# A change to a kernel

A Trainium2 kernel in raw Bass. Each change is traced through the code before it is run; then its result is given, and at the end why.

## The inputs

From the reference program:

~~~python
D_MODEL = 1024
BATCH = 1
SEQ = 512
DEPTH = 2
N_MEM = 256
EPS = 1e-6
MLA_HEADS = 8
MLA_Q_RANK = 384
MLA_KV_RANK = 256
MLA_NOPE = 64
MLA_ROPE = 32
MLA_V = 64
ROPE_BASE = 10000.0
Q_BLOCK = 128
HG_HEADS = 4
HG_KEY = 128
HG_VAL = 128
HG_CHUNK = 64
HG_KW = HG_HEADS * HG_KEY
HG_VW = HG_HEADS * HG_VAL
GM_GROUPS = 4
GM_GROUP_CH = 128
GM_CHUNK = 128
GM_WIDTH = GM_GROUPS * GM_GROUP_CH
X_HEADS = 4
X_HEAD_DIM = D_MODEL // X_HEADS
D_FF = -(-8 * D_MODEL // (3 * 256)) * 256
IN_SIZES = (MLA_Q_RANK, MLA_KV_RANK, MLA_ROPE,
            HG_KW, HG_KW, HG_VW, HG_VW,
            2 * GM_WIDTH,
            3 * D_MODEL)
IN_WIDTH = sum(IN_SIZES)
kernel_name = "hybrid_mla_hgrn2_gmlp_block"
_drawn_inputs = setup_inputs
def setup_inputs(seed: int = 0) -> dict:
    key = jax.random.key(seed)
    ks = iter(jax.random.split(key, 40))
    f32 = jnp.float32
    def w(shape, fan_in):
        return jax.random.normal(next(ks), shape, f32) * fan_in ** -0.5
    def gain(shape):
        return 1.0 + 0.05 * jax.random.normal(next(ks), shape, f32)
    L = DEPTH
    x = jax.random.normal(next(ks), (BATCH, SEQ, D_MODEL), f32)
    mem = jax.random.normal(next(ks), (BATCH, N_MEM, D_MODEL), f32)
    offset = jax.random.randint(next(ks), (BATCH, 1), 0, 1024, dtype=jnp.int32)
    positions = offset + jnp.arange(SEQ, dtype=jnp.int32)[None, :]
    return {
        "x": x, "mem": mem, "positions": positions,
        "mix_norm": gain((L, D_MODEL)),
        "w_in": w((L, D_MODEL, IN_WIDTH), D_MODEL),
        "mla_q_norm": gain((L, MLA_Q_RANK)),
        "mla_w_uq": w((L, MLA_Q_RANK, MLA_HEADS * (MLA_NOPE + MLA_ROPE)), MLA_Q_RANK),
        "mla_kv_norm": gain((L, MLA_KV_RANK)),
        "mla_w_ukv": w((L, MLA_KV_RANK, MLA_HEADS * (MLA_NOPE + MLA_V)), MLA_KV_RANK),
        "hg_lower_bounds": 0.5 * jax.random.normal(next(ks), (L, HG_KW), f32),
        "hg_head_norm": gain((L, HG_VAL)),
        "gm_ln_g": gain((L, GM_WIDTH)),
        "gm_ln_b": 0.02 * jax.random.normal(next(ks), (L, GM_WIDTH), f32),
        "gm_w_s": w((L, GM_GROUPS, GM_CHUNK, GM_CHUNK), GM_CHUNK),
        "gm_b_s": 1.0 + 0.02 * jax.random.normal(next(ks), (L, GM_GROUPS, GM_CHUNK), f32),
        "w_branch_a": w((L, MLA_HEADS * MLA_V, D_MODEL), MLA_HEADS * MLA_V),
        "w_branch_b": w((L, HG_VW, D_MODEL), HG_VW),
        "w_branch_c": w((L, GM_WIDTH, D_MODEL), GM_WIDTH),
        "w_mix_out": w((L, D_MODEL, D_MODEL), D_MODEL),
        "xa_norm": gain((L, D_MODEL)),
        "mem_norm": gain((L, D_MODEL)),
        "xa_w_q": w((L, D_MODEL, D_MODEL), D_MODEL),
        "xa_w_kv": w((L, D_MODEL, 2 * D_MODEL), D_MODEL),
        "xa_w_o": w((L, D_MODEL, D_MODEL), D_MODEL),
        "ffn_norm": gain((L, D_MODEL)),
        "ffn_w_in": w((L, D_MODEL, 2 * D_FF), D_MODEL),
        "ffn_w_out": w((L, D_FF, D_MODEL), D_FF),
        "final_norm": gain((D_MODEL,)),
    }
def setup_inputs(seed=0):
    import zlib
    import numpy as np
    out = dict(_drawn_inputs(seed))
    spreads = {}
    factors = {'mla_q_norm': 8.0,
     'mla_kv_norm': 6.441,
     'hg_lower_bounds': 12.187,
     'gm_ln_g': 3.35,
     'gm_ln_b': 8.0,
     'gm_b_s': 6.175,
     'xa_norm': 8.0,
     'mem_norm': 5.479}
    for name, (base, spread) in spreads.items():
        noise = np.random.default_rng([zlib.crc32(name.encode()), seed]).standard_normal(out[name].shape)
        drawn = base * np.exp(spread * noise) if base else spread * noise
        out[name] = __import__('jax').numpy.asarray(drawn.astype(out[name].dtype))
    for name, factor in factors.items():
        out[name] = (out[name] * factor).astype(out[name].dtype)
    return out
~~~

## The kernel

This version passes the check below. Parts that the changes do not touch are left out, as marked.

~~~python
from contextlib import ExitStack
import numpy as np
import concourse.bass as bass
from concourse import mybir
F32 = mybir.dt.float32
F32R = mybir.dt.float32r
BF16 = mybir.dt.bfloat16
I32 = mybir.dt.int32
ALU = mybir.AluOpType
ACT = mybir.ActivationFunctionType
AX = mybir.AxisListType
P = 128
DM, T, L, NM = 1024, 512, 2, 256
EPS = 1e-6
KT = DM // P
TT = T // P
QR, KVR, NOPE, ROPE, VD, HA = 384, 256, 64, 32, 64, 8
HG, CH = 4, 64
NCH = T // CH
XH, XD = 4, 256
FF = 2816
FT = FF // P
O_CQ, O_CKV = 0, QR
O_KR = O_CKV + KVR
O_HQ = O_KR + ROPE
O_HF, O_HI, O_HG = O_HQ + 512, O_HQ + 1024, O_HQ + 1536
O_GU = O_HQ + 2048
O_GV = O_GU + 512
O_GATE = O_GV + 512
NEG = -1e30
VECS = [("mix_norm", 8, L), ("final_norm", 8, 1), ("xa_norm", 8, L), ("mem_norm", 8, L), ("ffn_norm", 8, L), ("mla_q_norm", 3, L),
        ("mla_kv_norm", 2, L), ("hg_head_norm", 1, L), ("gm_ln_g", 4, L), ("gm_ln_b", 4, L),
        ("hg_lower_bounds", 4, L)]
VROW, VCUR, VN = {}, {}, {}
_r = _c = 0
for _n, _k, _l in VECS:
    VROW[_n], VCUR[_n], VN[_n] = _r, _c, _k
    _r += _k * _l
    _c += _k
VROWS, VCOLS = _r, _c
LEVELS = [32, 16, 8, 4, 2, 1]
NL = len(LEVELS)
CUM, SUF = NL, NL + 1
C_ID, C_TRI, C_IDB, C_NEGB, C_SEG = 0, P, 2 * P, 5 * P // 2, 3 * P
C_MASK = C_SEG + (NL + 2) * CH
C_FREQ = C_MASK + (NL + 1) * CH
CCOLS = C_FREQ + 2
TABLES = 4
# ... lines 49 to 68 left out
    c[:, C_FREQ + 1] = np.where(i % ROPE < half, -1.0, 1.0)
    return c
PART_OF = [(3,), (0, 1), (2,)]
PARTS = 3 * HA // 4
def part(s):
    return s // 3, PART_OF[s % 3]
def key_blocks(blocks):
    return [(kb, [i for i in blocks if i >= kb]) for kb in range(max(blocks) + 1)]
def plan():
    u = lambda name, j=0: ("u", name, j)
    p = [u("gv", 0), ("lb",), u("gv", 1), ("norm", "mix"), u("gv", 2), ("spread",), u("gv", 3), ("angle", 0), u("hf", 0), ("gm_mean",), ("gm_ws",)]
    p += [u("gu", 0), ("f_1", 0), ("gm_var",), u("gu", 1), ("gm_sum",), ("f_2", 0), u("gu", 2), ("f_3", 0), ("angle", 1), u("gu", 3), ("f_4", 0), ("angle", 2)]
    p += [("gm_mix",), u("hi", 0), ("angle", 3), u("hi", 1), ("angle", 4), u("hi", 2), ("sin",), u("hi", 3), u("hq", 0), ("hg_lf", 0), u("hg", 0)]
    for h in range(HG):
        n = h + 1
        more = n < HG
        nxt = [u("hf", n), u("hq", n), None, u("hg", n)] if more else [u("cq", 0), u("cq", 1), u("cq", 2), u("gate_b", 0)]
        p += ([("hg_lf", h)] if h else [("hg_exp", 0, 0)]) + [u("gate_c", 2 * h)]
        p += [("hg_exp", h, 0), u("y_c", 2 * h), ("hg_rs", h - 1), nxt[0]] if h else [nxt[0], u("y_c", 2 * h)]
        p += [("hg_attn", h, 0), u("gate_c", 2 * h + 1), ("hg_state", h, 0)] + ([("f_1", n)] if more else [])
        p += ([("hg_norm", h - 1)] if h else []) + [u("y_c", 2 * h + 1), ("hg_exp", h, 1), nxt[1], ("hg_out", h, 0)] + ([("f_2", n)] if more else [])
        p += ([("hg_ob", h - 1)] if h else [])
        p += [("hg_attn", h, 1)] + ([nxt[2]] if nxt[2] else []) + [("hg_state", h, 1)] + ([("f_3", n), ("f_4", n)] if more else []) + [nxt[3], ("hg_out", h, 1)]
    p += [("cq_split",), u("ckv", 0), ("norm_q",), ("hg_rs", HG - 1), u("ckv", 1), u("kr"), u("qr"), ("norm_kv",), ("hg_norm", HG - 1)]
    p += [("kr_rot",), u("qn", 0), ("rkv",), ("q_rot", 0), ("hg_ob", HG - 1), ("q_rot", 1), u("kn"), u("v"), u("qn", 1), u("gate_b", 1)]
    f = [x for h in range(8) for x in (u("y_b", h), u("gate_b", h + 2) if h < 6 else u("gate_a", h - 6))]
    for s in range(PARTS):
        now, f = (f[:3], f[3:]) if s < 4 else (f[:2], f[2:])
        p += [("mla_s", s), now[0]] + ([("mla_v", s - 1)] if s else []) + [("mla_n", s)] + now[1:] + [("mla_t", s)]
    p += [("begin", "y_a", 0), ("mla_v", PARTS - 1), ("begin", "y_a", 1)]
    for j in range(8):
        p += ([u("gate_a", j)] if j > 1 else []) + ([("mem_1",)] if j == 4 else [("mem",)] if j == 6 else []) + [u("y_a", j)]
    p += [u("xk", 0), u("xk", 1)] + [u("mix", j) for j in range(8)]
    p += [u("xk", 2), u("xk", 3), u("xq", 0), ("norm", "xa"), u("xq", 1), u("xq", 2), ("x_s", 0), u("xq", 3), u("xk", 4)]
    p += [("x_s", 1), ("x_t", 0), u("xk", 5)] + [u("xv", j) for j in range(4)] + [("x_t", 1), u("xq", 4), ("x_v", 0)]
# ... lines 104 to 110 left out
PLAN = plan()
READERS_PLAN = list(PLAN)
# ... lines 113 to 115 left out
UNITS = [s[1:] for s in PLAN if s[0] == "u"]
UNIT_AT = {s: n for n, s in enumerate(UNITS)}
NU = len(UNITS)
FO_KT = [8, 8, 6]
GATES = [u for u in UNITS if u[0][:5] == "gate_"]
GATE_AT = {u: i for i, u in enumerate(GATES)}
Y_OF = [("y_" + u[0][-1], u[1]) for u in GATES]
NS, NR = 4, 3
LEFT_OUT = UNIT_AT[("y_b", 3)]
PLACE = [n + (n >= LEFT_OUT) for n in range(NU)]
assert (NU + 1) % NS == 0 and (NU + 1) % NR == 0
def user(place):
    return place - (place >= LEFT_OUT)
def freed(n):
    places = [PLACE[n] + NS] + ([PLACE[n] + 1 + NS] if PLACE[n] + 1 == LEFT_OUT else [])
    return [user(q) for q in places if q != LEFT_OUT and user(q) < NU]
TOKEN_MAJOR = ("gv", "hi")
PRODUCTS = {"qn": 2, "qr": 2, "kn": 4, "v": TT}
TRANSFERS = {"qn": QR // P, "qr": QR // P, "kn": KVR // P, "v": KVR // P}
def last_of(name, j):
    return ("u", name, j * PRODUCTS[name] + PRODUCTS[name] - 1) if name in PRODUCTS else ("u", name, j)
def shape_of(name, j):
    if name == "cq" or name == "ckv":
        return KT, P
    if name in ("y_a", "y_b", "y_c"):
        return 4, P
    if name in TOKEN_MAJOR:
        return 2, HG * P
    if name in ("qn", "qr"):
        return QR // P, 2 * P
    if name in ("kn", "v"):
        return KVR // P, HA * VD
    if name == "xv":
        return 2, 512
    if name == "fo":
        return FO_KT[j % 3], P
    return KT, P
def build(nc, a, out, known):
# ... lines 154 to 157 left out
    with ExitStack() as ctx:
        sems = {}
        def sem(name):
            if name not in sems:
                sems[name] = ctx.enter_context(nc.semaphore(name))
            return sems[name]
        for e in ("tensor", "vector", "scalar", "gpsimd"):
            sem(e + "_done")
        def did(engine, *step):
            count[engine] = count.get(engine, 0) + 1
            counted["mark"][step] = (engine, phase[0], count[engine])
            return sem(engine + "_done"), 1
        def after(l, *step):
            engine, of, n = mark.get(step, ("tensor", "before", 1))
            s = sem(engine + "_done")
            if of == "before":
                return s, n
            b, t = base.get(engine, 1), total.get(engine, 1)
            if of == "after":
                return s, b + L * t + n
            if phase[0] == "after":
                return s, b + (L - 1) * t + n
            return s, l * t + (b + n)
        def own(l, engine):
            n = count.get(engine, 0)
            s = sem(engine + "_done")
            if phase[0] == "before":
                return s, n
            b, t = base.get(engine, 1), total.get(engine, 1)
            return (s, l * t + (b + n)) if phase[0] == "layer" else (s, b + L * t + n)
        def before(l, *step):
            engine, _, n = mark.get(step, ("tensor", "before", 1))
            b, t = base.get(engine, 1), total.get(engine, 1)
            return sem(engine + "_done"), l * t + max(b + n - t, 1)
        def earlier(l, engine):
            b, t = base.get(engine, 1), total.get(engine, 1)
            return sem(engine + "_done"), l * t + b
        def starts(engine):
            phase[0] = "before"
            count[engine] = 0
        def layers(engine):
            counted["base"][engine] = count[engine]
            phase[0] = "layer"
            count[engine] = 0
        def ends(engine):
            counted["total"][engine] = count[engine]
            phase[0] = "after"
            count[engine] = 0
        TILE = 2048
        start = (nc.sbuf_base + 31) // 32 * 32
        def at(name, tile, shape, dt=F32):
            return nc.alloc_sbuf_tensor_at(name, shape, dt, offset=start + int(tile * TILE))
        xT = at("xT", 0, [P, KT, T])
        hH = at("hH", 8, [P, KT, T], F32R)
        hL = at("hL", 16, [P, KT, T], F32R)
        raw = at("raw", 24, [P, NR, 1024])
        wH = at("wH", 30, [P, NS, 1024], F32R)
# ... lines 215 to 224 left out
        vecs = at("vecs", 53, [P, P])
# ... lines 226 to 237 left out
        RA, RB, RC = B0 + 8, B0 + 16, B0 + 24
        gate = at("gate", RC, [P, 2, T])
        ytmp = at("ytmp", RC + 2, [P, T])
        sqs = at("sqs", RC + 3, [P, T])
        sq = at("sq", RC + 4, [P, 2, T])
# ... lines 243 to 246 left out
        W = RC + 8
# ... lines 248 to 257 left out
        hk, hq = hkq[:, :, 0, :], hkq[:, :, 1, :]
# ... lines 259 to 275 left out
        cq = [at("cq" + str(k), W + place, [P, T]) for k, place in enumerate((0, 1, 4))]
# ... lines 277 to 321 left out
        PS = ctx.enter_context(nc.psum_tensor("PS", [P, 8, 512], F32))
        def bank(*step):
            return PS[:, bank_of.get(step, 0), :]
        def heads_of(t, s):
            quad, blocks = part(s)
            return t[:, 2 * quad:2 * quad + 2, blocks[0] * P:(blocks[-1] + 1) * P]
        def col(name, j=0):
            return cur[:, VCUR[name] + j:VCUR[name] + j + 1]
        block = ctx.enter_context(nc.Block())
        def low_done(l, n):
            return sem("weights_low"), l * NU + (n + 1 + NR)
        def source(l, name, j):
            def cols(w, lo, n, k0=0, kt=None):
                rows_ = w.shape[1] if kt is None else kt * P
                return w[bass.ds(l, 1), k0:k0 + rows_, lo:lo + n].rearrange("o (k p) n -> p (o k) n", p=P)
# ... lines 337 to 362 left out
        def quarter(n):
            c = slice(n * DM // 4, (n + 1) * DM // 4)
            return xin[:, :, c], a["x"][0].rearrange("(i p) d -> p i d", p=P)[:, :, c]
        def transfers(n):
            return TRANSFERS.get(UNITS[n][0], 1)
        def weights_of(n, t, slots, b=0):
            kt, m = shape_of(*UNITS[n])
            t = t[:, PLACE[n] % slots, :]
            if UNITS[n][0] in ("qn", "kn"):
                t = t[:, 0:kt * m]
                return t.rearrange("p (f e b c) -> p b f e c" if slots == NR else "p (f b e c) -> p b f e c", e=2, b=2, c=NOPE)[:, b]
            if UNITS[n][0] != "kr":
                return t[:, 0:kt * m]
            if slots == NR:
                return t[:, 0:KT * ROPE].rearrange("p (k o c) -> p k o c", o=1, c=ROPE).broadcast_to([P, KT, 4, ROPE])
            return t[:, 0:kt * m].rearrange("p (k g c) -> p k g c", g=4, c=ROPE)
        @block.sync
        def _(sp):
            starts("sync")
            sp.dma_start(*quarter(0)).then_inc(sem("x_in0"), 16)
            sp.dma_start(rows[0:VROWS, :], a["vectors"]).then_inc(sem("vectors_in"), 16)
            sp.dma_start(*quarter(1)).then_inc(sem("x_in1"), 16)
            sp.sem_inc(sem("weights_low"), NR)
            layers("sync")
            with sp.Fori(0, L) as l:
                for n, (name, j) in enumerate(UNITS):
                    kt, m = shape_of(name, j)
                    sp.wait_ge(*low_done(l, user(PLACE[n] - NR)))
                    if (name, j) == ("cq", 0) or name in ("qn", "qr", "kn", "v"):
                        sp.sem_inc(sem("cq_slot_free"), 1)
                    into = sem(f"raw_in{PLACE[n] % NR}")
                    if name == "kr":
                        m = ROPE
                    dst = raw[:, PLACE[n] % NR, 0:kt * m].rearrange("p (k n) -> p k n", k=kt)
                    if name in ("v", "kn"):
                        c0 = NOPE if name == "v" else 0
                        src = a["mla_w_ukv"][bass.ds(l, 1)].rearrange("o (k p) (h c) -> p (o k) h c", p=P, c=NOPE + VD)
                        dst = dst.rearrange("p k (h c) -> p k h c", c=VD)
                        for k in range(kt):
                            sp.dma_start(dst[:, k], src[:, k, :, c0:c0 + VD]).then_inc(into, 16)
                    elif name == "qn":
                        src = a["mla_w_uq"][bass.ds(l, 1)].rearrange("o (k p) (h c) -> p (o k) h c", p=P, c=NOPE + ROPE)
                        dst = dst.rearrange("p k (h c) -> p k h c", c=NOPE)
                        for k in range(kt):
                            sp.dma_start(dst[:, k], src[:, k, 4 * j:4 * j + 4, 0:NOPE]).then_inc(into, 16)
                    elif name == "qr":
                        src = a["mla_w_uq"][bass.ds(l, 1)].rearrange("o (k p) (h c) -> p (o k) h c", p=P, c=NOPE + ROPE)
                        dst = dst.rearrange("p k (h c) -> p k h c", c=ROPE)
                        for k in range(kt):
                            sp.dma_start(dst[:, k], src[:, k, :, NOPE:NOPE + ROPE]).then_inc(into, 16)
                    else:
                        sp.dma_start(dst, source(l, name, j)).then_inc(into, 16)
            ends("sync")
        def raw_in(l, n):
            s = PLACE[n] % NR
            same = [q for q in range(NU) if PLACE[q] % NR == s]
            return sem(f"raw_in{s}"), l * 16 * sum(map(transfers, same)) + 16 * sum(transfers(q) for q in same if q <= n)
        @block.gpsimd
        def _(pool):
            starts("gpsimd")
            nc.gpsimd.memset(ones[:], 1.0).then_inc(*did("gpsimd", "ones"))
            for kt in range(KT - 1):
                pool.wait_ge(*after(None, "x0", kt))
                if kt >= 3:
                    pool.wait_ge(*after(None, "sqs", "start", kt - 2))
                nc.gpsimd.tensor_tensor(sqs[:] if kt == 0 else sq[:, kt % 2, :], xT[:, kt, :], xT[:, kt, :], ALU.mult)\
                    .then_inc(*did("gpsimd", "sq", "start", kt))
            layers("gpsimd")
            with pool.Fori(0, L) as l:
                pool.wait_ge(*raw_in(l, 0))
                pool.wait_ge(*before(l, "u", *UNITS[user(PLACE[0] - NS + NU + 1)]))
                pool.sem_inc(sem("first_weights"), 1)
                nc.gpsimd.tensor_copy(weights_of(0, wH, NS), weights_of(0, raw, NR)).then_inc(*did("gpsimd", "hi", 0))
            ends("gpsimd")
        @block.tensor
        def _(pe):
            starts("tensor")
            readers, fresh = [None] * 8, [False] * 8
            turn = [0]
            def take(l, step, reader, keep=False):
                b = 7 if keep else turn[0] % 7
                turn[0] += not keep
                if fresh[b]:
                    pe.wait_ge(*before(l, *last_reader.get(b, ("x0", 0))))
                elif readers[b]:
                    pe.wait_ge(*after(l, *readers[b]))
                fresh[b] = False
                readers[b] = reader
                counted["bank"][step] = b
                return PS[:, b, :]
            pe.wait_ge(sem("ident_in"), 16)
            for kt in range(KT):
# ... lines 455 to 457 left out
                for i in range(TT):
                    last = nc.tensor.transpose(b[:, i * P:(i + 1) * P], xin[:, i, kt * P:(kt + 1) * P], ident[:])
                last.then_inc(*did("tensor", "x_t", kt))
                if kt == 0:
                    b = take(None, ("vecs_t",), ("vecs",))
                    pe.wait_ge(sem("vectors_in"), 16)
                    nc.tensor.transpose(b[:, 0:VROWS], rows[0:VROWS, :], ident[0:VROWS, 0:VROWS]).then_inc(*did("tensor", "vecs_t"))
            pe.wait_ge(*after(None, "x0", KT - 2))
            pe.wait_ge(*after(None, "x0", KT - 1))
            layers("tensor")
            BEGUN = {"xo": KT // 2, "y_a": 2}
            def unit(l, name, j, begin=False):
                n = UNIT_AT[(name, j)]
                s = PLACE[n] % NS
                kts, m = shape_of(name, j)
                first = (name, j) == UNITS[0]
                if first:
                    pe.wait_ge(*after(l, "hi", n))
                else:
                    pe.wait_ge(*low_done(l, n))
                def product(o, xh, xl, first=True, last=True, key=None, k0=0, ks=None):
                    for k in ks or range(kts):
                        if key:
                            pe.wait_ge(*after(l, *key(k)))
                        w0, w1 = wH[:, s, k * m:(k + 1) * m], wL[:, s, k * m:(k + 1) * m]
                        nc.tensor.matmul(o, w0, xh(k0 + k), start=(first and k == 0), stop=False)
                        nc.tensor.matmul(o, w0, xl(k0 + k), start=False, stop=False)
                        ins = nc.tensor.matmul(o, w1, xh(k0 + k), start=False, stop=(last and k == kts - 1))
                    return ins
                def in_two(xh, xl, key):
                    if begin:
                        return product(take(l, me, ("ev", name, j)), xh, xl, key=key, ks=range(BEGUN[name]))
                    return product(PS[:, counted["bank"][me], :], xh, xl, key=key, ks=range(BEGUN[name], kts))
# ... lines 491 to 582 left out
            with pe.Fori(0, L) as l:
# ... lines 584 to 586 left out
                for step in PLAN:
# ... lines 588 to 795 left out
                    elif kind == "x_t":
                        h = step[1]
                        for kb in range(2):
                            o = take(l, ("x_t", h, kb), ("xpt", h, kb))
                            for i in range(TT):
                                if kb == 0:
                                    pe.wait_ge(*after(l, "xpn", h, i))
                                ins = nc.tensor.transpose(o[:, i * P:(i + 1) * P], xp[:, h % 2, i, kb * P:(kb + 1) * P], ident[:])
                            ins.then_inc(*did("tensor", "x_t", h, kb))
                    elif kind == "x_v":
                        h = step[1]
# ... lines 807 to 826 left out
            for i, g in [(0, 0), (1, 0), (2, 0), (3, 0), (0, 1), (1, 1), (2, 1), (3, 1)]:
                if (i, g) == (TT - 1, 1):
                    o = take(None, ("nrm", "final"), ("std", "final"), keep=True)
                    pe.wait_ge(*after(None, "sqs", "final"))
                    for q in range(TT):
                        ins = nc.tensor.matmul(o[:, q:q + 1], sqs[:, q * P:(q + 1) * P], ones[:, 0:1], start=True, stop=True)
# ... lines 833 to 839 left out
        def _(act):
            starts("scalar")
            act.dma_start(ident[:], a["consts"][:, C_ID:C_ID + P]).then_inc(sem("ident_in"), 16)
            act.dma_start(*quarter(2)).then_inc(sem("x_in2"), 16)
            act.dma_start(*quarter(3)).then_inc(sem("x_in3"), 16)
            for t, c0 in ((tri[:], C_TRI), (freq, C_FREQ), (identB[:].bitcast(F32), C_IDB), (negB[:].bitcast(F32), C_NEGB)):
                act.dma_start(t, a["consts"][:, c0:c0 + t.shape[-1]]).then_inc(sem("tables_in"), 16)
            def high(l, which, j, gain_):
                nc.scalar.activation(hH[:, j, :], xT[:, j, :], ACT.Copy, scale=gain_).then_inc(*did("scalar", "h_hi", which, j))
            def square_of(l, which, j):
                nc.scalar.activation(sqs[:] if j == 0 else sq[:, j % 2, :], xT[:, j, :], ACT.Square)\
                    .then_inc(*did("scalar", "sq", which, j))
            for kt in range(KT):
                if kt % 2 == 0:
                    act.wait_ge(*after(None, "x_t", kt))
                    nc.scalar.activation(xT[:, kt, :], bank("x_t", kt), ACT.Copy).then_inc(*did("scalar", "x0", kt))
                if kt >= KT // 2:
                    continue
                if kt == 0:
                    act.wait_ge(*after(None, "vecs"))
                    act.wait_ge(*own(None, "scalar"))
                elif kt % 2:
                    act.wait_ge(*after(None, "x0", kt))
                else:
                    act.wait_ge(*own(None, "scalar"))
                high(None, "start", kt, vecs[:, VROW["mix_norm"] + kt:VROW["mix_norm"] + kt + 1])
            layers("scalar")
            def split(l, n):
                act.wait_ge(*raw_in(l, n))
                if PLACE[n] >= NS:
                    nm, j = UNITS[user(PLACE[n] - NS)]
                    act.wait_ge(*after(l, *last_of(nm, j)))
                else:
                    act.wait_ge(*before(l, "u", *UNITS[user(PLACE[n] - NS + NU + 1)]))
                if UNITS[n][0] in ("qn", "kn"):
                    nc.scalar.activation(weights_of(n, wH, NS, 1), weights_of(n, raw, NR, 1), ACT.Copy)
                nc.scalar.activation(weights_of(n, wH, NS), weights_of(n, raw, NR), ACT.Copy).then_inc(*did("scalar", "hi", n))
            def residual(l, j, which, last_unit):
                act.wait_ge(*after(l, "ev", last_unit, j))
                if which != "mix" or j < KT // 2:
                    high(l, which, j, col({"mix": "mix_norm", "xa": "xa_norm", "ffn": "ffn_norm"}[which], j))
                if j >= 3:
                    act.wait_ge(*after(l, "sqs", which, j - 2))
                square_of(l, which, j)
            def root(l, which):
                act.wait_ge(*after(l, "nrm", which))
                nc.scalar.activation(rh[:], bank("nrm", which), ACT.Sqrt, scale=1.0 / DM, bias=EPS).then_inc(*did("scalar", "std", which))
            with act.Fori(0, L) as l:
                act.wait_ge(*earlier(l, "vector"))
                act.wait_ge(*after(None, "x0", KT - 1))
                split(l, 1)
                for k in (4, 5):
                    high(l, "mix_last", k, col("mix_norm", k))
                split(l, 2)
                for k in (6, 7):
                    high(l, "mix_last", k, col("mix_norm", k))
                square_of(l, "mix_last", KT - 1)
                split(l, 3)
                act.dma_start(gws[:], a["gm_w_s"][bass.ds(l, 1)].rearrange("o g t s -> t (o g) s")).then_inc(sem("gws_in"), 16)
                act.dma_start(gbs[:].rearrange("p g t -> p (g t)"),
                              a["gm_b_s"].rearrange("l g t -> l (g t)")[bass.ds(l, 1), :].broadcast_to([P, T]))\
                    .then_inc(sem("gbs_in"), 16)
                act.dma_start(mask[:].rearrange("p n t -> p (n t)"), a["consts"][:, C_MASK:C_MASK + (NL + 1) * CH]).then_inc(sem("mask_in"), 16)
                act.dma_start(pos[:], a["positions"].broadcast_to([P, T])).then_inc(sem("pos_in"), 16)
                act.dma_start(seg[:], a["consts"][:, C_SEG:C_SEG + (NL + 2) * CH]).then_inc(sem("seg_in"), 16)
                for step in READERS_PLAN:
                    kind = step[0]
                    if kind == "u":
# ... lines 908 to 915 left out
                        elif name in TOKEN_MAJOR:
                            if j == 3:
                                for i in range(TT):
# ... lines 919 to 924 left out
                                    else:
                                        nc.scalar.activation(hvt[i][:], bank("hi", i), ACT.Copy, scale=rmt[:, i:i + 1]).then_inc(*did("scalar", "hi_ev", i))
                        elif name in ("hq", "hg"):
                            act.wait_ge(*after(l, "sc", name, j))
# ... lines 929 to 941 left out
                        elif name in ("cq", "ckv"):
# ... lines 943 to 946 left out
                            else:
                                s_ = ytmp[:] if j == 0 else csq[:]
                                if j == 0:
                                    act.wait_ge(*after(l, "norm_q_sum"))
                                    act.wait_ge(*after(l, "ev", "y_c", 7))
                            nc.scalar.activation(s_, src, ACT.Square).then_inc(*did("scalar", "ev", name, j))
                            if name == "ckv":
                                nc.scalar.activation(ckH[:, j, :], src, ACT.Copy, scale=col("mla_kv_norm", j)).then_inc(*did("scalar", "ckv_hi", j))
                        elif name == "v":
                            for i in range(TT):
                                act.wait_ge(*after(l, "u", name, i))
                                if i == 0:
                                    act.wait_ge(*after(l, "rkt_r"))
                                nc.scalar.activation(mv[:, i, :], bank("u", name, i), ACT.Copy, scale=rkt[:, i:i + 1]).then_inc(*did("scalar", "ev", name, i))
                        elif name == "xk":
                            act.wait_ge(*after(l, *me))
                            nc.scalar.activation(xkH[:, j, :], bank(*me)[:, 0:NM], ACT.Copy).then_inc(*did("scalar", "xk_hi", j))
                        elif name == "xv":
                            if j % 4 == 3:
# ... lines 966 to 971 left out
                        elif name == "xq":
                            act.wait_ge(*after(l, "sc", "xq", j))
                            nc.scalar.activation(xqH[:, j, :], xq[:, j % 2, :], ACT.Copy).then_inc(*did("scalar", "xq_hi", j))
                        elif name == "fg":
                            act.wait_ge(*after(l, "sc", name, j))
# ... lines 977 to 986 left out
                    elif kind == "spread":
                        act.wait_ge(*after(l, "spread"))
                        nc.scalar.activation(rh[:], bank("spread"), ACT.Copy).then_inc(*did("scalar", "rh", "mix"))
                    elif kind == "norm":
                        root(l, step[1])
# ... lines 992 to 1095 left out
                    elif kind == "mla_t":
# ... lines 1097 to 1100 left out
                        for hh in (0, 2):
                            act.wait_ge(*after(l, "mla_t", s, hh))
                            nc.scalar.activation(mpt[hh][:, 0:n], bank("mla_t", s, hh)[:, 0:n], ACT.Copy).then_inc(*did("scalar", "pt", s, hh))
                    elif kind == "mla_v":
                        s = step[1]
                        act.wait_ge(*after(l, "mla_v", s))
                        dst, src = heads_of(oaH, s), bank("mla_v", s)
                        nc.scalar.activation(dst, src[:, 0:2 * dst.shape[-1]].rearrange("p (c t) -> p c t", c=2), ACT.Copy).then_inc(*did("scalar", "oa_hi", s))
                        if s == PARTS - 1:
                            act.dma_start(mt[:], a["mem"][0].rearrange("(i p) d -> p i d", p=P)).then_inc(sem("mem_in"), 16)
# ... lines 1111 to 1122 left out
                    elif kind == "x_s":
                        h = step[1]
                        act.wait_ge(*after(l, "xp_max", h))
                        if h >= 2:
                            act.wait_ge(*after(l, "x_t", h - 2, 1))
                        for i in range(TT):
                            nc.scalar.activation(xp[:, h % 2, i, :], bank("x_s", h, i // 2)[:, (i % 2) * NM:(i % 2 + 1) * NM], ACT.Exp,
                                                 scale=float(XD) ** -0.5, bias=smx[:, h % 2, 1, i:i + 1],
                                                 accum_out=smx[:, h % 2, 2, i:i + 1]).then_inc(*did("scalar", "xp", h, i))
                    elif kind == "x_t":
# ... lines 1133 to 1135 left out
                        for kb in range(2):
                            act.wait_ge(*after(l, "x_t", h, kb))
                            nc.scalar.activation(xptH[:, h % 2, kb, :], bank("x_t", h, kb), ACT.Copy).then_inc(*did("scalar", "xpt_hi", h, kb))
                    elif kind == "x_v":
                        h = step[1]
                        for d in range(2):
                            act.wait_ge(*after(l, "x_v", h, d))
                            nc.scalar.activation(xoH[:, 2 * h + d, :], bank("x_v", h, d), ACT.Copy).then_inc(*did("scalar", "xo_hi", 2 * h + d))
                    if kind == "u" and step[1] == "y_a":
                        j = step[2]
                        act.wait_ge(*after(l, "acc", "y_a", j))
                        nc.scalar.activation(mgH[:, j, :], acc[:, j, :], ACT.Copy).then_inc(*did("scalar", "mg_hi", j))
                    if kind == "u" and step[1] == "fu":
                        j = step[2]
                        act.wait_ge(*after(l, "ev", "fu", j))
                        nc.scalar.activation(fH[:, j, :], fm[:, j % 2, :], ACT.Copy).then_inc(*did("scalar", "f_hi", j))
            ends("scalar")
            for kt in range(KT):
                act.wait_ge(*after(None, "ev", "fo", kt) if kt >= KT // 2 else (sem("mix_h_ready"), L * KT + kt + 1))
                if kt == KT - 1:
                    nc.scalar.activation(sq[:, kt % 2, :], xT[:, kt, :], ACT.Square).then_inc(*did("scalar", "sq", "final"))
                nc.scalar.activation(xT[:, kt, :], xT[:, kt, :], ACT.Copy, scale=vecs[:, VROW["final_norm"] + kt:VROW["final_norm"] + kt + 1])\
                    .then_inc(*did("scalar", "final_g", kt))
# ... lines 1159 to 1162 left out
            for i in range(TT):
                act.wait_ge(*after(None, "out_t", i, 0))
                nc.scalar.activation(otok[:, i, 0:512], bank("out_t", i, 0), ACT.Copy, scale=rft[:, i:i + 1]).then_inc(*did("scalar", "otok", i, 0))
            for i in range(TT):
                act.wait_ge(*after(None, "otok", i, 0))
# ... lines 1168 to 1171 left out
        def _(dve):
            starts("vector")
            V = nc.vector
            dve.wait_ge(*after(None, "vecs_t"))
            V.tensor_copy(vecs[:, 0:VROWS], bank("vecs_t")[:, 0:VROWS]).then_inc(*did("vector", "vecs"))
            dve.wait_ge(*after(None, "vecs"))
            V.tensor_copy(cur[:, VCUR["mix_norm"]:VCUR["mix_norm"] + KT], vecs[:, VROW["mix_norm"]:VROW["mix_norm"] + KT])\
                .then_inc(*did("vector", "cur", "start"))
            def low_x(l, which, j, hi, gain_):
                dve.wait_ge(*after(l, "h_hi", hi, j))
                V.scalar_tensor_tensor(out=hL[:, j, :], in0=xT[:, j, :], scalar=gain_, in1=hH[:, j, :].bitcast(F32),
                                       op0=ALU.mult, op1=ALU.subtract)\
                    .then_inc(*((sem("mix_h_ready"), 1) if which == "mix" else did("vector", "h_lo", which, j)))
            def add_square(l, which, j, sq_of, last=False):
                if j < 1:
                    return
                dve.wait_ge(*after(l, "sq", sq_of, j))
                dve.wait_ge(*own(l, "vector"))
                V.tensor_tensor(sqs[:], sqs[:], sq[:, j % 2, :], ALU.add).then_inc(
                    *(did("vector", "sqs", which) if last else did("vector", "sqs", which, j)))
            for kt in range(KT):
                if kt % 2:
                    dve.wait_ge(*after(None, "x_t", kt))
                    V.tensor_copy(xT[:, kt, :], bank("x_t", kt)).then_inc(*did("vector", "x0", kt))
                if kt < KT // 2:
                    low_x(None, "mix", kt, "start", vecs[:, VROW["mix_norm"] + kt:VROW["mix_norm"] + kt + 1])
            for kt in range(1, KT - 1):
                add_square(None, "start", kt, "start")
            layers("vector")
            def residual(l, name, j, which, step):
                dve.wait_ge(*after(l, *step))
                V.tensor_tensor(xT[:, j, :], xT[:, j, :], bank(*step) if name != "fo" else bank("fo", j), ALU.add)\
                    .then_inc(*did("vector", "ev", name, j))
                g = {"mix": "mix_norm", "xa": "xa_norm", "ffn": "ffn_norm"}[which]
                for k in ([j - 1] if j and name != "fo" else []) + ([KT - 1] if j == KT - 1 and which != "mix" else []):
                    low_x(l, which, k, which, col(g, k))
                    add_square(l, which, k, which, last=(k == KT - 1))
            def normed(l, me, dst, src, scale):
                V.tensor_tensor(dst, src, scale, ALU.mult).then_inc(*did("vector", *me))
            def low(l, dst, src, hi, waits, *step):
                dve.wait_ge(*after(l, *waits))
                V.tensor_tensor(dst, src, hi.bitcast(F32), ALU.subtract).then_inc(*did("vector", *step))
            def angle_op(k):
                x_ = ang[:]
# ... lines 1216 to 1222 left out
                c3 = two_pi - c1 - c2
                if k == 0:
                    return V.tensor_scalar(turns, x_, 1.0 / two_pi, 0.25 * q, ALU.mult, ALU.add)
                if k in (1, 2):
                    return V.tensor_scalar(turns, turns, 1.5 * 2 ** 23, None, ALU.add if k == 1 else ALU.subtract)
                if k in (3, 4, 5):
                    return V.scalar_tensor_tensor(out=red_, in0=turns, scalar=-(c1, c2, c3)[k - 3], in1=x_ if k == 3 else red_,
                                                  op0=ALU.mult, op1=ALU.add)
                if k == 6:
                    return V.tensor_scalar(red_, red_, q * float(np.pi / 2), 3.1415925, ALU.add, ALU.min)
                return V.tensor_scalar(red_, red_, -3.1415925, None, ALU.max)
            def weight_low(l, n):
                dve.wait_ge(*after(l, "hi", n))
                if UNITS[n][0] in ("qn", "kn"):
                    V.tensor_tensor(weights_of(n, wL, NS, 1), weights_of(n, raw, NR, 1), weights_of(n, wH, NS, 1).bitcast(F32), ALU.subtract)
                V.tensor_tensor(weights_of(n, wL, NS), weights_of(n, raw, NR), weights_of(n, wH, NS).bitcast(F32), ALU.subtract)\
                    .then_inc(sem("weights_low"), 1)
            with dve.Fori(0, L) as l:
                dve.wait_ge(*earlier(l, "vector"))
                weight_low(l, 0)
                weight_low(l, 1)
                for k in (4, 5):
                    low_x(l, "mix", k, "mix_last", col("mix_norm", k))
                weight_low(l, 2)
                for k in (6, 7):
                    low_x(l, "mix", k, "mix_last", col("mix_norm", k))
                add_square(l, "mix", KT - 1, "mix_last", last=True)
                weight_low(l, 3)
                for name, k, ll in VECS:
                    if name not in ("mix_norm", "final_norm", "hg_lower_bounds"):
                        V.tensor_copy(cur[:, VCUR[name]:VCUR[name] + k], vecs[:, bass.ds(l * k + VROW[name], k)])\
                            .then_inc(*did("vector", "cur", name))
                for step in READERS_PLAN:
                    kind = step[0]
                    if step == ("norm", "mix"):
                        dve.wait_ge(*after(l, "std", "mix"))
                        V.reciprocal(rmt[:], rmt[:]).then_inc(*did("vector", "rstd", "mix"))
                    elif kind == "norm":
                        which = step[1]
                        dve.wait_ge(*after(l, "std", which))
                        V.reciprocal(rh[:], rh[:]).then_inc(*did("vector", "rstd", which))
                    elif kind == "lb":
                        R = VROW["hg_lower_bounds"]
                        lay = lambda t, k: t[:, 4 * k:4 * k + 4]
                        raw_lb = vecs[:, R:R + 4 * L]
                        top = lbw[:, 7, 0:4]
                        dve.wait_ge(*after(None, "vecs"))
                        V.tensor_copy(top, lay(raw_lb, 0)).then_inc(*did("vector", "lb_t"))
                        for k in range(1, L):
# ... lines 1272 to 1277 left out
                        dve.wait_ge(*after(l, "lb_exp"))
                        V.tensor_tensor(top, lay(lbw[:, 1], 0), lay(lbw[:, 1], 1), ALU.add).then_inc(*did("vector", "lb_sum"))
                        for k in range(2, L):
                            dve.wait_ge(*own(l, "vector"))
                            V.tensor_tensor(top, top, lay(lbw[:, 1], k), ALU.add).then_inc(*did("vector", "lb_sum", k))
                        dve.wait_ge(*own(l, "vector"))
                        V.reciprocal(top, top).then_inc(*did("vector", "lb_r"))
# ... lines 1285 to 1287 left out
                        for k in range(1, L):
                            dve.wait_ge(*own(l, "vector"))
                            V.tensor_tensor(lay(lbw[:, 1], k), lay(lbw[:, 1], k), lay(lbw[:, 1], k - 1), ALU.add).then_inc(*did("vector", "lb_c", k))
                        dve.wait_ge(*own(l, "vector"))
                        for k in range(L):
                            V.tensor_tensor(lay(lbw[:, 6], k), lay(lbw[:, 1], k), lay(lbw[:, 1], 0), ALU.subtract).then_inc(*did("vector", "lb_l", k))
                        dve.wait_ge(*own(l, "vector"))
                        V.tensor_scalar(lbv[:, 0, :], lbw[:, 6], -1.0, 1.0, ALU.mult, ALU.add).then_inc(*did("vector", "lb_one"))
                        for rnd, (src, dst) in enumerate(((lbw[:, 6], lbv[:, 2, :]), (lbv[:, 0, :], lbv[:, 1, :]))):
                            dve.wait_ge(*own(l, "vector"))
# ... lines 1298 to 1308 left out
                            dve.wait_ge(*own(l, "vector"))
                            V.tensor_tensor(lbw[:, 2], lbw[:, 2], lbw[:, 3], ALU.add).then_inc(*did("vector", "lb_f", rnd))
                            dve.wait_ge(*own(l, "vector"))
                            V.tensor_tensor(dst, lbw[:, 2], lbw[:, 5], ALU.add).then_inc(*did("vector", "lb_log", rnd))
                        dve.wait_ge(*own(l, "vector"))
                        V.tensor_scalar(lbv[:, 3, :], lbv[:, 2, :], -1.0, None, ALU.mult).then_inc(*did("vector", "lb_neg"))
# ... lines 1315 to 1317 left out
                    elif kind == "angle":
# ... lines 1319 to 1321 left out
                        for k in range(4 * step[1], min(4 * step[1] + 4, 18)):
                            dve.wait_ge(*own(l, "vector"))
                            angle_op(k).then_inc(*did("vector", "angle", k))
                    elif kind == "sin":
                        dve.wait_ge(sem("seg_in"), l * 16 + 16)
# ... lines 1327 to 1336 left out
                    elif kind == "gm_var":
# ... lines 1338 to 1340 left out
                        for i in range(TT):
                            V.tensor_scalar(gv[:, i, :], gv[:, i, :], gms[:, 1, i:i + 1], gms[:, 3, i:i + 1], ALU.add, ALU.mult).then_inc(*did("vector", "gm_n", i))
                    elif kind == "gm_sum":
                        dve.wait_ge(*after(l, "gm_sum"))
                        dve.wait_ge(sem("gbs_in"), l * 16 + 16)
                        for g in range(4):
                            V.scalar_tensor_tensor(out=gbs[:, g, :], in0=bank("gm_sum")[:, g * P:(g + 1) * P], scalar=col("gm_ln_b", g),
                                                   in1=gbs[:, g, :], op0=ALU.mult, op1=ALU.add).then_inc(*did("vector", "gb", g))
                    elif kind == "gm_mix":
                        for g in range(4):
# ... lines 1351 to 1403 left out
                            V.tensor_tensor(mprod[:], mask[:], bank("hg_attn", h, half, i)[:, 0:(NL + 1) * CH].rearrange("p (n t) -> p n t", t=CH),
                                            ALU.mult).then_inc(*did("vector", "attn_m", h, half, i))
# ... lines 1406 to 1428 left out
                        V.tensor_tensor(onrm[:].rearrange("p (i v) -> p i v", i=TT), bank("hg_out", h).rearrange("p (i v) -> p i v", i=TT),
                                        osum.rearrange("p (i o) -> p i o", o=1).broadcast_to([P, TT, P]), ALU.mult).then_inc(*did("vector", "o_n", h))
# ... lines 1431 to 1504 left out
                            V.tensor_copy(cur[:, VCUR["mix_norm"]:VCUR["mix_norm"] + KT], vecs[:, bass.ds(l * KT + (VROW["mix_norm"] + KT), KT)])\
# ... lines 1506 to 1650 left out
def kernel(**inputs):
# ... lines 1652 to 1657 left out
    for _ in range(3):
        nc = bacc.Bacc("TRN2", target_bir_lowering=False, num_devices=1, dynamic_dma_scratch_size=1024)
        a = {name: nc.dram_tensor("in_" + name, v.shape, mybir.dt.from_np(v.dtype), kind="ExternalInput").ap()
             for name, v in arrays.items()}
        out = nc.dram_tensor("out", (1, T, DM), F32, kind="ExternalOutput").ap()
# ... lines 1663 to 1666 left out
~~~

## The check

Each version is built for the chip and then run in the instruction-level simulator with its race detector on. The run must end, and the outputs must be finite and agree with the reference within bounds. A version can fail by a data race, a semaphore race, a deadlock, NaN or inf, wrong values, a read of memory that it has not written, or a refusal by the build. The simulator fills memory that was never written with NaN and refuses most reads of bytes that still belong to an earlier tile.

## Change 1, to the kernel above

~~~diff
--- before.py
+++ after.py
@@ -78,17 +78,17 @@
     u = lambda name, j=0: ("u", name, j)
     p = [u("gv", 0), ("lb",), u("gv", 1), ("norm", "mix"), u("gv", 2), ("spread",), u("gv", 3), ("angle", 0), u("hf", 0), ("gm_mean",), ("gm_ws",)]
     p += [u("gu", 0), ("f_1", 0), ("gm_var",), u("gu", 1), ("gm_sum",), ("f_2", 0), u("gu", 2), ("f_3", 0), ("angle", 1), u("gu", 3), ("f_4", 0), ("angle", 2)]
-    p += [("gm_mix",), u("hi", 0), ("angle", 3), u("hi", 1), ("angle", 4), u("hi", 2), ("sin",), u("hi", 3), u("hq", 0), ("hg_lf", 0), u("hg", 0)]
+    p += [("gm_mix",), u("hq", 0), ("angle", 3), u("hg", 0), u("hi", 0), ("angle", 4), u("hi", 1), u("hi", 2), ("sin",), ("hg_lf", 0), u("hi", 3), ("hg_exp", 0, 0)]
     for h in range(HG):
         n = h + 1
         more = n < HG
-        nxt = [u("hf", n), u("hq", n), None, u("hg", n)] if more else [u("cq", 0), u("cq", 1), u("cq", 2), u("gate_b", 0)]
-        p += ([("hg_lf", h)] if h else [("hg_exp", 0, 0)]) + [u("gate_c", 2 * h)]
-        p += [("hg_exp", h, 0), u("y_c", 2 * h), ("hg_rs", h - 1), nxt[0]] if h else [nxt[0], u("y_c", 2 * h)]
+        nxt = [u("hf", n), u("hq", n), u("hg", n)] if more else [u("cq", 0), u("cq", 1), u("cq", 2)]
+        p += ([("hg_lf", h), u("gate_c", 2 * h), ("hg_out", h - 1, 1), ("hg_exp", h, 0), u("y_c", 2 * h), ("hg_rs", h - 1), nxt[0]] if h else
+              [u("gate_c", 2 * h), nxt[0], u("y_c", 2 * h)])
         p += [("hg_attn", h, 0), u("gate_c", 2 * h + 1), ("hg_state", h, 0)] + ([("f_1", n)] if more else [])
         p += ([("hg_norm", h - 1)] if h else []) + [u("y_c", 2 * h + 1), ("hg_exp", h, 1), nxt[1], ("hg_out", h, 0)] + ([("f_2", n)] if more else [])
         p += ([("hg_ob", h - 1)] if h else [])
-        p += [("hg_attn", h, 1)] + ([nxt[2]] if nxt[2] else []) + [("hg_state", h, 1)] + ([("f_3", n), ("f_4", n)] if more else []) + [nxt[3], ("hg_out", h, 1)]
+        p += [("hg_attn", h, 1), nxt[2], ("hg_state", h, 1)] + ([("f_3", n), ("f_4", n)] if more else [u("gate_b", 0), ("hg_out", h, 1)])
     p += [("cq_split",), u("ckv", 0), ("norm_q",), ("hg_rs", HG - 1), u("ckv", 1), u("kr"), u("qr"), ("norm_kv",), ("hg_norm", HG - 1)]
     p += [("kr_rot",), u("qn", 0), ("rkv",), ("q_rot", 0), ("hg_ob", HG - 1), ("q_rot", 1), u("kn"), u("v"), u("qn", 1), u("gate_b", 1)]
     f = [x for h in range(8) for x in (u("y_b", h), u("gate_b", h + 2) if h < 6 else u("gate_a", h - 6))]
@@ -421,18 +421,23 @@
         def _(pool):
             starts("gpsimd")
             nc.gpsimd.memset(ones[:], 1.0).then_inc(*did("gpsimd", "ones"))
+            def first_weights(l):
+                pool.wait_ge(*raw_in(l, 0))
+                if l:
+                    pool.wait_ge(*before(l, "u", *UNITS[user(PLACE[0] - NS + NU + 1)]))
+                nc.gpsimd.tensor_copy(weights_of(0, wH, NS), weights_of(0, raw, NR)).then_inc(sem("first_weights"), 1)
+            first_weights(0)
             for kt in range(KT - 1):
                 pool.wait_ge(*after(None, "x0", kt))
-                if kt >= 3:
-                    pool.wait_ge(*after(None, "sqs", "start", kt - 2))
-                nc.gpsimd.tensor_tensor(sqs[:] if kt == 0 else sq[:, kt % 2, :], xT[:, kt, :], xT[:, kt, :], ALU.mult)\
-                    .then_inc(*did("gpsimd", "sq", "start", kt))
+                if kt:
+                    pool.wait_ge(*own(None, "gpsimd"))
+                nc.gpsimd.tensor_tensor(sqs[:] if kt == 0 else sq[:, 0, :], xT[:, kt, :], xT[:, kt, :], ALU.mult).then_inc(*did("gpsimd", "sq", "start", kt))
+                if kt:
+                    pool.wait_ge(*own(None, "gpsimd"))
+                    nc.gpsimd.tensor_tensor(sqs[:], sqs[:], sq[:, 0, :], ALU.add).then_inc(*did("gpsimd", "sqs", "start", kt))
+            for l in range(1, L):
+                first_weights(l)
             layers("gpsimd")
-            with pool.Fori(0, L) as l:
-                pool.wait_ge(*raw_in(l, 0))
-                pool.wait_ge(*before(l, "u", *UNITS[user(PLACE[0] - NS + NU + 1)]))
-                pool.sem_inc(sem("first_weights"), 1)
-                nc.gpsimd.tensor_copy(weights_of(0, wH, NS), weights_of(0, raw, NR)).then_inc(*did("gpsimd", "hi", 0))
             ends("gpsimd")
         @block.tensor
         def _(pe):
@@ -472,7 +477,7 @@
                 kts, m = shape_of(name, j)
                 first = (name, j) == UNITS[0]
                 if first:
-                    pe.wait_ge(*after(l, "hi", n))
+                    pe.wait_ge(sem("first_weights"), l + 1)
                 else:
                     pe.wait_ge(*low_done(l, n))
                 def product(o, xh, xl, first=True, last=True, key=None, k0=0, ks=None):
@@ -849,20 +854,21 @@
             def square_of(l, which, j):
                 nc.scalar.activation(sqs[:] if j == 0 else sq[:, j % 2, :], xT[:, j, :], ACT.Square)\
                     .then_inc(*did("scalar", "sq", which, j))
-            for kt in range(KT):
-                if kt % 2 == 0:
-                    act.wait_ge(*after(None, "x_t", kt))
-                    nc.scalar.activation(xT[:, kt, :], bank("x_t", kt), ACT.Copy).then_inc(*did("scalar", "x0", kt))
-                if kt >= KT // 2:
-                    continue
+            def x_in(kt):
+                act.wait_ge(*after(None, "x_t", kt))
+                nc.scalar.activation(xT[:, kt, :], bank("x_t", kt), ACT.Copy).then_inc(*did("scalar", "x0", kt))
+            def high_in(kt):
+                act.wait_ge(*after(None, "x0", kt))
                 if kt == 0:
                     act.wait_ge(*after(None, "vecs"))
-                    act.wait_ge(*own(None, "scalar"))
-                elif kt % 2:
-                    act.wait_ge(*after(None, "x0", kt))
-                else:
-                    act.wait_ge(*own(None, "scalar"))
                 high(None, "start", kt, vecs[:, VROW["mix_norm"] + kt:VROW["mix_norm"] + kt + 1])
+            x_in(0)
+            high_in(0)
+            high_in(1)
+            for kt in (2, 4, 6):
+                x_in(kt)
+            high_in(2)
+            high_in(3)
             layers("scalar")
             def split(l, n):
                 act.wait_ge(*raw_in(l, n))
@@ -885,9 +891,10 @@
                 act.wait_ge(*after(l, "nrm", which))
                 nc.scalar.activation(rh[:], bank("nrm", which), ACT.Sqrt, scale=1.0 / DM, bias=EPS).then_inc(*did("scalar", "std", which))
             with act.Fori(0, L) as l:
+                split(l, 1)
                 act.wait_ge(*earlier(l, "vector"))
+                act.wait_ge(*after(None, "x0", KT - 2))
                 act.wait_ge(*after(None, "x0", KT - 1))
-                split(l, 1)
                 for k in (4, 5):
                     high(l, "mix_last", k, col("mix_norm", k))
                 split(l, 2)
@@ -1189,14 +1196,18 @@
                 dve.wait_ge(*own(l, "vector"))
                 V.tensor_tensor(sqs[:], sqs[:], sq[:, j % 2, :], ALU.add).then_inc(
                     *(did("vector", "sqs", which) if last else did("vector", "sqs", which, j)))
-            for kt in range(KT):
-                if kt % 2:
-                    dve.wait_ge(*after(None, "x_t", kt))
-                    V.tensor_copy(xT[:, kt, :], bank("x_t", kt)).then_inc(*did("vector", "x0", kt))
-                if kt < KT // 2:
-                    low_x(None, "mix", kt, "start", vecs[:, VROW["mix_norm"] + kt:VROW["mix_norm"] + kt + 1])
-            for kt in range(1, KT - 1):
-                add_square(None, "start", kt, "start")
+            def x_in(kt):
+                dve.wait_ge(*after(None, "x_t", kt))
+                V.tensor_copy(xT[:, kt, :], bank("x_t", kt)).then_inc(*did("vector", "x0", kt))
+            def low_in(kt):
+                low_x(None, "mix", kt, "start", vecs[:, VROW["mix_norm"] + kt:VROW["mix_norm"] + kt + 1])
+            x_in(1)
+            low_in(0)
+            low_in(1)
+            for kt in (3, 5, 7):
+                x_in(kt)
+            low_in(2)
+            low_in(3)
             layers("vector")
             def residual(l, name, j, which, step):
                 dve.wait_ge(*after(l, *step))
@@ -1232,7 +1243,7 @@
                     return V.tensor_scalar(red_, red_, q * float(np.pi / 2), 3.1415925, ALU.add, ALU.min)
                 return V.tensor_scalar(red_, red_, -3.1415925, None, ALU.max)
             def weight_low(l, n):
-                dve.wait_ge(*after(l, "hi", n))
+                dve.wait_ge(*(after(l, "hi", n) if n else (sem("first_weights"), l + 1)))
                 if UNITS[n][0] in ("qn", "kn"):
                     V.tensor_tensor(weights_of(n, wL, NS, 1), weights_of(n, raw, NR, 1), weights_of(n, wH, NS, 1).bitcast(F32), ALU.subtract)
                 V.tensor_tensor(weights_of(n, wL, NS), weights_of(n, raw, NR), weights_of(n, wH, NS).bitcast(F32), ALU.subtract)\
@@ -1246,6 +1257,7 @@
                 weight_low(l, 2)
                 for k in (6, 7):
                     low_x(l, "mix", k, "mix_last", col("mix_norm", k))
+                dve.wait_ge(*after(None, "sqs", "start", KT - 2))
                 add_square(l, "mix", KT - 1, "mix_last", last=True)
                 weight_low(l, 3)
                 for name, k, ll in VECS:
~~~

### Trace

1. The hunks, in order.
   - `plan`: `hq 0` and `hg 0` move before `hi`. `hg_lf 0` moves before `hi 3`, and `hg_exp 0 0` before the head loop. `hg_out h-1 1` moves into head h for h ≥ 1. `hg n` moves one step forward, before `hg_state h 1`.
   - Pool: `first_weights` becomes a function run before the loop for l = 0 and after it for l = 1, incrementing semaphore `first_weights`. The start squares use only `sq[:, 0, :]`, and Pool adds them into `sqs`. Its `Fori` goes.
   - `unit` on TensorE waits on `first_weights` for the first unit.
   - ScalarE start: `x_in` and `high_in` are reordered. In the loop, `split(l, 1)` moves first and a wait on `x0` 6 is added.
   - VectorE start: reordered, with the start adds gone. `weight_low(l, 0)` waits on `first_weights`. A wait on `sqs start 6` is added before `add_square(l, "mix", 7)`.

2. Unit set. Old tail of head h < 3: `hf n`, `hq n`, `hg n`; of head 3: `cq 0`, `cq 1`, `cq 2`, `gate_b 0`. The new version has the same, with `gate_b 0` in the last trip's else branch. `hg_out h 1` occurs for h = 0, 1, 2 through the next head's `h-1`, and for h = 3 in the else branch. `hg_exp 0 0` occurs once. No unit is lost or doubled, so NU and the two modulo assertions stand.

3. Is the new order legal for the first head? `hi` is token-major and accumulates over four units into four banks, evacuated at j == 3. Between `hi 2` and `hi 3` stands `hg_lf 0`. Would a `take` inside it meet a bank whose reader is `hi_ev`? Seven banks rotate and four are held, so up to three takes are free. The number taken by `hg_lf` is in left-out lines; the printed lines show no conflict.

4. `hg_out h-1 1` now follows `hg_lf h` and `gate_c 2h`, but precedes `hg_exp h 0`, which produces head h's exponentials. It also stays before `hg_rs h-1` and `hg_norm h-1`, the consumers of its sums. In head 1: `hg_lf 1`, `gate_c 2`, `hg_out 0 1`, `hg_exp 1 0`, `y_c 2`, `hg_rs 0`. Its bank must already survive the takes of `hg_lf h`, `gate_c 2h`, `hg_exp h 0` and `y_c 2h` until `o_n`, since `hg_rs h-1` reads `bank("hg_out", h)` after them in the old order too. That would exceed the seven-bank rotation unless the bank is the kept one; the take itself is left out. Whether `hg_lf h` waits on `hg_out h-1 1` is also unprinted.

5. `hg n` earlier: on the old path `hg_ob h-1` came before both `hg_attn h 1` and `hg n`. It still does in program order, so a two-deep gate buffer would keep the same predecessor. `hg 0` now precedes `angle 4` and `sin`. Possible sharing with their scratch depends on left-out placements.

6. Pool's first copy. `raw_in(0, 0)` needs the DMA of unit 0. Sync waits `low_done(0, -3)` = 0 + (-3+1+3) = 1, and `sem_inc(weights_low, 3)` precedes it. No dependence on Pool, so no cycle. The x DMAs are not behind Pool either. wH slot 0 has no prior weights, so dropping `before` at l = 0 loses no weight reader.

7. Pool's second copy, l = 1, sits outside a loop with a Python integer. It waits `raw_in0` ≥ 16·S + 16, S being the slot's transfers per layer, and then `before(1, ...)` = t + max(b+n-t, 1), which covers the last layer-0 use of wH slot 0. If the maximum picks 1, the wait is t+1, still inside layer 0's count b+t. TensorE reaches that without needing `first_weights` = 2. Pool has no later work to block.

8. Can `first_weights` be met by different increments? Only two printed Pool copies raise it, and the second waits for nearly all of layer 0. The increment is on the copy itself. TensorE and VectorE wait l+1: 1, then 2. All printed `("hi", 0)` waits are replaced: `unit` takes the semaphore and `weight_low` does so for n = 0. `split` is called for other units. Pool's layer total becomes 0, with no printed layer-phase Pool step left to use it. How the first unit's wL product is ordered lies in the left-out part of `unit`, whose printed wait changes only from one copy signal to another.

9. Pool squares by hand. kt = 0: write `sqs`. kt = 1: own wait, write `sq[:, 0]`, own wait, add to `sqs`. kt = 2: own wait covers the add before `sq[:, 0]` is overwritten. kt = 6 is last, signalling `sqs start 6`. The Trainium skill warns (GPSIMD Engine Reference) that consecutive Pool instructions are no barrier between Q7 cores; every dependent pair here has a wait. Operands are SBUF fp32, legal for Pool.

10. Does anything meet `sqs` or `sq` while Pool is late? ScalarE's `square_of(l, "mix_last", 7)` writes `sq[:, 1]`, which Pool no longer touches. VectorE's add waits for `sq mix_last 7`, its own count, and now `sqs start 6`. That closes the access to `sqs`. At l = 1 the old Pool wait is satisfied, and own = t+b covers counted VectorE adds of layer 0. Nothing prints an xT write before the residuals, which lie behind the norm.

11. VectorE's base is now the count at `x0 7`, because `low_in(2)` and `low_in(3)` raise `mix_h_ready`. Thus `earlier(0, "vector")` no longer covers those two, nor Pool's sums. ScalarE next writes hH 4 to 7, apart from hH 2 and 3. `cur` mix columns were copied before, so they are covered. Later ScalarE DMAs into `gws`, `mask`, `pos` and `seg` have unprinted places; overlap with `sq[:, 0]` is not shown.

12. ScalarE start: `x_in(0)`, `high_in(0)` after `vecs`, then `high_in(1)` needs VectorE's `x0 1`. VectorE does `x_in(1)` before waiting on `h_hi start 0`, so there is no cycle. TensorE banks: x_t 0 in bank 0, vecs_t in 1, x_t 1 to 5 in 2 to 6, x_t 6 in bank 0 after its reader, x_t 7 in bank 1 after `vecs`. Both readers run first. `high_in(2)` waits `x0 2`; `high_in(3)` waits VectorE's `x0 3`; `low_in(3)` waits `h_hi 3`, which carries xT 3. `mix_h_ready` still rises in order 0 to 3.

13. `split(l, 1)` before `earlier(l, "vector")`: it writes wH slot 1 after `raw_in` and `before`. At l = 1 the prior slot-1 unit on TensorE had waited `low_done`, so VectorE's read of wH had also ended. For `high(4)` to `high(7)`, `x0` 6 is now explicit for ScalarE's own copies and `x0` 7 for VectorE's. `weight_low(1, 0)` writes wL slot 0 only after `first_weights` 2, which carries the TensorE release.

14. Weighing. The printed start-up and weight paths all close. The riskiest new access is VectorE's add into `sqs` after Pool's sums, closed by `dve.wait_ge(*after(None, "sqs", "start", KT - 2))`. What remains is the plan's reordering against left-out `hg_lf`, `hg_out` and buffer-placement lines, where a cycle or an overlap is possible but not shown. The forecast is a pass.

Verdict before the run: it passes the check (chance of passing: 70 in 100).

### Result

The version passed the check.

## Why change 1 passed

A near version failed with a data race:

~~~text
RaceCondition: Single-core race (core 0)
READ(xT_49) without proper synchronization with prior op WRITE(xT_49) which is Activation instruction #12, but this READ is only synchronized with Activation instructions through #11.
Prior Instruction I-9038 : ACT Activation wait:S[tensor_done]>=6 out=[dt.float32@xT_49_set+2048:[[4096, 128], [1, 512]]] in=[dt.float32@PS_set+2560:[[4096, 128], [1, 512]], 0, 1, 0] func=ActivationFunctionType.Copy  update:S[scalar_done]++1
[cut]
~~~

From that version to this one:

~~~diff
--- before.py
+++ after.py
@@ -892,7 +892,8 @@
                 nc.scalar.activation(rh[:], bank("nrm", which), ACT.Sqrt, scale=1.0 / DM, bias=EPS).then_inc(*did("scalar", "std", which))
             with act.Fori(0, L) as l:
+                split(l, 1)
                 act.wait_ge(*earlier(l, "vector"))
+                act.wait_ge(*after(None, "x0", KT - 2))
                 act.wait_ge(*after(None, "x0", KT - 1))
-                split(l, 1)
                 for k in (4, 5):
                     high(l, "mix_last", k, col("mix_norm", k))
~~~

The easiest place to break is ScalarE reading back its own start-up copies of `xT`. The message's write takes `PS_set+2560`, bank 5, after `tensor_done` 6, and writes `xT_49_set+2048`. With 512 elements a column block, that is `x0` 4. The reader is cut from the message; likely it is `high(l, "mix_last", 4, ...)` on ScalarE.

In the passing kernel before the change, `act.wait_ge(*earlier(l, "vector"))` covered this. VectorE's start count ended with the `add_square` calls, which waited for Pool's squares, and Pool had waited for `x0` 4 and 6. The change moves those adds to Pool, so VectorE's base ends at `x0` 7, count 6. By then VectorE has waited for ScalarE only up to `h_hi` 1. `high_in(2)` adds a wait for `x0` 2, which fits "only synchronized with Activation instructions through #11"; #12 is `x0` 4.

The line `act.wait_ge(*after(None, "x0", KT - 2))` waits for `scalar_done` 6, one past `x0` 4's count of 5, and so covers both copies. Moving `split(l, 1)` adds no wait for them. The deciding rule follows from the message and the repair together, since the message's reader is cut and the added wait is on ScalarE: a same-engine read on ScalarE needs a wait that covers the write's completion, directly or through another engine, or an explicit drain. The Trainium skill's Vector page measures such stale reads, including a ScalarE accumulator output used as the next op's `scale`. This exact pair on a chip is not run.

The trace in hindsight. Step 13 decided it: "`x0` 6 is now explicit for ScalarE's own copies". Step 11 found the shortened VectorE base but did not say that it dropped the cover of `x0` 4 and 6, and step 14 named the `sqs` add as the riskiest access instead.

Step 1 is false: "`hg n` moves one step forward". It moves ahead of three steps: `hg_state h 1`, `f_3 n` and `f_4 n`.

Steps 3, 4, 5 and 11 leaned on left-out lines for banks and buffer places; the two-deep gate buffer was a guess. The pass settles, for the simulator, the doubts about `hg_lf`, `hg_out`, the earlier `hg` and the scratch overlap.

To carry over. When work is moved off an engine whose completion count other engines wait on, list every write which that count covered through other engines, including the waiting engine's own earlier writes, and check that each still has a wait before it is read.
